# Forward pass of a network of mixing and feed-forward layers

A Trainium2 kernel in Tile, and a series of changes to it. Each change is traced through the code, then its result is given.

Activations are held feature-major as eight [128, 512] tiles. Weight chunks come in by sync DMA into three `raw` buffers and are split into a float32r high part on ScalarE and a low part on VectorE, with four buffers each; `dense` multiplies every block by three matmuls into one of eight PSUM banks, divided among the tags `d`, `s`, `t` and `o` as 3, 2, 2 and 1. The mixing phases are made of generator jobs which `pipeline` interleaves stage by stage, and norms of one phase are stepped between the matmuls of the next. In `stick`, scores stay in PSUM, their softplus is subtracted back through matmuls by `tri` and `neg1`, a matmul adds `smask`, and an exponential gives the weights. Tile derives slots and semaphores from the traced accesses, and `in_order` adds edges that fix the order on chosen engines.

## The inputs

The reference program's inputs, by name, type and shape:

~~~text
x: float32 [1, 512, 1024]
norm_mix_pre: float32 [2, 1024]
norm_mix_post: float32 [2, 1024]
norm_mlp_pre: float32 [2, 1024]
norm_mlp_post: float32 [2, 1024]
w_in: float32 [2, 1024, 3200]
attn_rel_bias: float32 [2, 6, 257]
conv_w: float32 [2, 31, 256]
conv_b: float32 [2, 256]
conv_ln_g: float32 [2, 256]
conv_ln_b: float32 [2, 256]
w_out: float32 [2, 1024, 1024]
w_up: float32 [2, 1024, 4096]
w_down: float32 [2, 4096, 1024]
ffn1_norm_2: float32 [2, 1024]
ffn1_w_gate_2: float32 [2, 1024, 2816]
ffn1_w_up_2: float32 [2, 1024, 2816]
ffn1_w_down_2: float32 [2, 2816, 1024]
mix_norm_2: float32 [2, 1024]
w_in_2: float32 [2, 1024, 2354]
mla_q_norm_2: float32 [2, 256]
mla_w_uq_2: float32 [2, 256, 576]
mla_kv_norm_2: float32 [2, 128]
mla_w_ukv_2: float32 [2, 128, 768]
nsa_gate_bias_2: float32 [2, 18]
nsa_cmp_pos_k_2: float32 [2, 32, 64]
nsa_cmp_w1_k_2: float32 [2, 2048, 128]
nsa_cmp_w2_k_2: float32 [2, 128, 64]
nsa_cmp_pos_v_2: float32 [2, 32, 64]
nsa_cmp_w1_v_2: float32 [2, 2048, 128]
nsa_cmp_w2_v_2: float32 [2, 128, 64]
w_out_2: float32 [2, 1024, 1024]
ffn2_norm_2: float32 [2, 1024]
ffn2_w_gate_2: float32 [2, 1024, 2816]
ffn2_w_up_2: float32 [2, 1024, 2816]
ffn2_w_down_2: float32 [2, 2816, 1024]
final_norm_2: float32 [1024]
~~~

## The kernel

This version passes the check below. Parts that the changes do not touch are left out, as marked.

~~~python
from contextlib import ExitStack, contextmanager
import numpy as np
import concourse.bacc as bacc
import concourse.bass as bass
import concourse.tile as tile
from concourse import mybir
from concourse.bass_utils import run_bass_kernel_spmd
from concourse.masks import make_identity
F32 = mybir.dt.float32
F32R = mybir.dt.float32r
I32 = mybir.dt.int32
AF = mybir.ActivationFunctionType
ALU = mybir.AluOpType
AX = mybir.AxisListType
PSUM = bass.MemoryType.PSUM
T = 512
D = 1024
KD = D // 128
NEG = -1e30
EPS = 1e-6
HALVES = ((0, 256), (256, 512))
FULL = ((0, 512),)
# ... lines 23 to 30 left out
RAW_BUFS = 3
W_BUFS = 4
AHEAD = 2
WARM = 9
SLOTS = 50
MIX1 = dict(b=6, v=8, c=2)
MIX2 = dict(b=6, v=4, w=4, c=2, x=1)
FFN = dict(a=26)
BANKS = dict(d=3, s=2, t=2, o=1)
LAGS = dict(rq=(1, 0, 2, 3), rk=(2, 1, 3, 2), conv=(0, 1, 0, 1), rg=(1, 2, 2, 1), ca=(0, 2, 1, 1), cg=(0, 2, 0, 2),
# ... lines 41 to 49 left out
CONV_STEP = 2
HEAD1 = 4
HEAD2 = 2
HEAD_STEPS = 2
CHAIN = 2
FACTOR_LAG = 4
# ... lines 56 to 70 left out
def _cols_w_in2():
    a = lambda n: np.arange(n)
    off = np.cumsum([0, 256, 128, 32, 384, 128, 128, 128, 128, 128, 128, 18, 256, 256, 256])
    cq, ckv, kr, nq, kc, vc, ks, vs, kw, vw, gate, sq, sk, sv = off[:14]
    c = {}
    c["cq", 0] = cq + a(128)
    c["cq", 1] = cq + 128 + a(128)
    c["ckv"] = ckv + a(128)
    misc = np.full(128, -1)
    misc[0:32] = kr + a(32)
    misc[32:64] = kr + np.concatenate([16 + a(16), a(16)])
    misc[96:114] = gate + a(18)
    c["misc"] = misc
    for p in range(3):
        c["nq", p] = nq + np.concatenate([64 * p + a(64), 64 * (3 + p) + a(64)])
    c["kc"] = kc + a(128)
    c["vc"] = vc + a(128)
    c["ks"] = ks + a(128)
    c["kw"] = kw + a(128)
    c["nv"] = np.concatenate([vs + a(128), vw + a(128)])
    c["sv"] = sv + a(256)
    for p in range(2):
# ... lines 93 to 96 left out
    def __init__(self):
        self.chunks, self.pos, self.seq = [], {}, []
# ... lines 99 to 107 left out
    def lin(self, name, l, kname, cols):
        self.add(((kname, l, k), len(cols), (name, l, np.arange(128 * k, 128 * k + 128), cols)) for k in range(KD))
class Blank:
    def __getattr__(self, name):
        return self
    def __call__(self, *args, **kwargs):
        return self
    __getitem__ = __enter__ = __call__
    def __exit__(self, *args):
        return False
PAIRS = [(p, h) for p in range(3) for h in range(2)]
JOBS = dict(
# ... lines 120 to 124 left out
def _order(kinds):
    todo = {k: iter(v) for k, v in JOBS.items()}
    return [(k,) + next(todo[k]) for k in kinds.split()]
# ... lines 128 to 139 left out
    def down(key, name, l, part):
        p.add((key + (l, f, o), 128, (name, l, rr(f), rr(o))) for o in range(8) for f in range(*part))
# ... lines 142 to 194 left out
VEC = {}
def _vec_cols():
    n = 0
    def put(key, cols):
        nonlocal n
        VEC[key] = (n, cols)
        n += cols
# ... lines 202 to 216 left out
NVEC = _vec_cols()
def _pack_vec(inp):
    v = np.zeros((128, NVEC), np.float32)
    def put(key, a):
        o, n = VEC[key]
        v[:, o:o + n] = a
    for l in range(2):
        for nm in ("norm_mix_pre", "norm_mix_post", "norm_mlp_pre", "norm_mlp_post",
                   "ffn1_norm_2", "mix_norm_2", "ffn2_norm_2"):
            put((nm, l), inp[nm][l].reshape(8, 128).T)
        put(("conv_w", l), inp["conv_w"][l].reshape(31, 2, 128).transpose(2, 1, 0).reshape(128, 62))
        for nm in ("conv_b", "conv_ln_g", "conv_ln_b"):
            put((nm, l), inp[nm][l].reshape(2, 128).T)
        put(("mla_q_norm_2", l), inp["mla_q_norm_2"][l].reshape(2, 128).T)
        put(("mla_kv_norm_2", l), inp["mla_kv_norm_2"][l].reshape(1, 128).T)
        o, _ = VEC["nsa_gate_bias_2", l]
        v[96:114, o] = inp["nsa_gate_bias_2"][l]
        for nm in "kv":
            pe = inp[f"nsa_cmp_pos_{nm}_2"][l]
            put((f"pos_{nm}", l), np.concatenate([pe[0:16].T, pe[16:32].T], axis=0))
    o, n = VEC["final_norm_2", 0]
    v[:, o:o + n] = inp["final_norm_2"].reshape(8, 128).T
    return v
def _bias_master(rel_bias):
# ... lines 241 to 246 left out
def _tables():
# ... lines 248 to 266 left out
    tabs["ret"] = ret
    def rope(rot):
        h = rot // 2
        fr = (f(500000.0) ** (-np.arange(h, dtype=f) / f(h))).astype(f)
        a = (pos[None, :] * fr[:, None]).astype(f).astype(np.float64)
        return np.concatenate([np.cos(a)] * 2, 0), np.concatenate([-np.sin(a), np.sin(a)], 0)
    c, s = rope(16)
    nc_, ns = np.ones((128, T)), np.zeros((128, T))
    for g in range(2):
        nc_[64 * g:64 * g + 16] = c
        ns[64 * g:64 * g + 16] = s
    c, s = rope(32)
    tabs["rope"] = np.stack([nc_, ns, np.concatenate([c, s, c, s], 0)])
    q = np.arange(128)[:, None]
    k = np.arange(512)[None, :]
    tabs["causal"] = np.where(k - 384 > q, -NEG, 0.0)
    qq = np.arange(T).reshape(4, 128).T[:, :, None, None]
    b = np.arange(32)[None, None, None, :]
    ok = (16 * b + 31 <= qq) & (b < 31)
    tabs["cmpm"] = np.broadcast_to(np.where(ok, 0.0, -NEG), (128, 4, 6, 32)).reshape(128, 768)
    tabs["cmpv"] = (np.arange(T).reshape(4, 128).T >= 31).astype(f)
    return {k: np.ascontiguousarray(v, dtype=f) for k, v in tabs.items()}
CONSTS = ("ident", "one1", "m256", "m64", "tri", "neg1", "identr", "smask", "vec", "cmpv")
class Normed:
    def __init__(self, prog):
        self.hi, self.lo = ([prog.R(n) for _ in range(KD)] for n in ("hh", "hl"))
        self.rb, self.rt = prog.S(s="rb"), prog.SM("rt")
class Prog:
    def __init__(self, nc, tc, es, A, out, plan):
        self.nc, self.tc, self.A, self.out, self.plan = nc, tc, A, out, plan
        P = lambda n, b, **k: es.enter_context(tc.tile_pool(name=n, bufs=b, **k))
        self.cst = P("cst", 1)
        self.small = P("small", 24)
        self.rawp = P("raw", RAW_BUFS)
        self.wp = P("wts", W_BUFS)
        self.slots = P("s", SLOTS)
        self.dram = P("dram", 8, space=bass.MemoryType.DRAM)
        self.pools = {}
        self.ps = {t: P("ps_" + t, b, space=PSUM) for t, b in BANKS.items()}
        self.n = 0
        self.turn = 0
        self.pending, self.after = iter(()), iter(())
        self.eng = ENG0
        self.cur, self.loaded, self.live = -1, 0, {}
        self.asked, self.raws = 0, {}
        self.record = not plan.seq
        if not self.record:
            self.consts()
        else:
            self.__dict__.update(dict.fromkeys(CONSTS, nc))
            self.ones = dict.fromkeys((1024, 256, 128), nc)
    def phase(self, name, **bufs):
        es = ExitStack()
        self.pools = {t: es.enter_context(self.tc.tile_pool(name=self.nm(name + t), bufs=b)) for t, b in bufs.items()}
        return es
    def nm(self, s):
        self.n += 1
        return f"{s}_{self.n}"
    def S(self, dt=F32, s="t"):
        return self.slots.tile([128, 512], dt, tag="s", name=self.nm(s))
    def R(self, s="r"):
        return self.S(F32R, s)
    def AR(self, s="a"):
        return self.pools["a"].tile([128, 512], F32R, tag="a", name=self.nm(s))
    def big(self, dt=F32, s="big"):
        return self.pools["b"].tile([128, 1280], dt, tag="b", name=self.nm(s))
    def V(self, s="v"):
        return self.pools["v"].tile([128, 384], F32, tag="v", name=self.nm(s))
    def W(self, s="w"):
        return self.pools["w"].tile([128, 256], F32, tag="w", name=self.nm(s))
    def SM(self, s="sm"):
        return self.small.tile([128, 32], F32, tag="sm", name=self.nm(s))
    def bank(self, t, w):
        return self.ps[t].tile([128, w], F32, tag=t, name=self.nm("p" + t))
    def pd(self, w=512):
        return self.bank("d", w)
    def psc(self, w=512):
        return self.bank("s", w)
    def ptr(self, w=512):
        return self.bank("t", w)
    def po(self, w=512):
        return self.bank("o", w)
    def pf(self, w=512):
        turns = "".join(t * b for t, b in BANKS.items())
        self.turn = (self.turn + 1) % len(turns)
        return self.bank(turns[self.turn], w)
    @contextmanager
    def in_order(self, last, names):
# ... lines 355 to 357 left out
        seen = self.nc.cur_bb.bb.instructions
        n, engines = len(seen), [getattr(mybir.EngineType, e) for e in names.split()]
        yield
        for i in list(seen[n:]):
            if i.engine not in engines:
                continue
            if i.engine in last:
                self.tc.add_manual_dep(i, last[i.engine], mybir.DependencyInfo(
                    mybir.DependencyClass.NoSync, mybir.DependencyReason.DATA), reason="in_order")
            last[i.engine] = i.name
    def consts(self):
        nc, A = self.nc, self.A
        def c(nm, shape, dt=F32):
            return self.cst.tile(shape, dt, tag=nm, name=nm)
        self.ident = c("ident", [128, 128])
        make_identity(nc, self.ident)
        self.ones = {}
        for d in (1024, 256, 128):
            self.ones[d] = c(f"ones{d}", [128, 1])
            nc.vector.memset(self.ones[d], 1.0 / d)
        self.one1 = c("one1", [128, 1])
        nc.vector.memset(self.one1, 1.0)
        self.m256 = c("m256", [128, 128])
        nc.vector.memset(self.m256, 1.0 / 256)
        self.m64 = c("m64", [128, 128])
        nc.vector.memset(self.m64, 0.0)
        nc.vector.memset(self.m64[0:64, 0:64], 1.0 / 64)
        nc.vector.memset(self.m64[64:128, 64:128], 1.0 / 64)
        self.tri = c("tri", [128, 128], F32R)
        nc.gpsimd.memset(self.tri.bitcast(F32), -1.0)
        nc.gpsimd.affine_select(self.tri, self.tri, pattern=[[-1, 128]], compare_op=ALU.is_ge,
                                fill=0.0, base=0, channel_multiplier=1)
        self.neg1 = c("neg1", [128, 128], F32R)
        nc.gpsimd.memset(self.neg1.bitcast(F32), -1.0)
        self.identr = c("identr", [128, 128], F32R)
        nc.vector.tensor_copy(self.identr, self.ident)
        self.smask = c("smask", [128, 128], F32R)
        nc.gpsimd.memset(self.smask.bitcast(F32), NEG)
        nc.gpsimd.affine_select(self.smask, self.smask, pattern=[[-1, 128]], compare_op=ALU.is_ge,
                                fill=0.0, base=0, channel_multiplier=1)
        nc.scalar.activation(c("warm", [128, 1]), self.one1, AF.Copy)
        ps = self.po(128)
        for _ in range(WARM):
            nc.tensor.matmul(ps, self.m256, self.m256, start=True, stop=True)
        self.vec = c("vec", [128, NVEC])
        self.cmpv = c("cmpv", [128, 4])
    def late_consts(self):
        if not self.record:
            self.nc.sync.dma_start(self.cmpv, self.A["cmpv"])
    def v(self, key, l, j=0, n=1):
        o, _ = VEC[key, l]
        return self.vec[:, o + j:o + j + n]
# ... lines 410 to 419 left out
    def fetch_raw(self, end):
        seq = self.plan.seq
        while self.asked < min(end, len(seq)):
# ... lines 423 to 425 left out
            raw = self.raws[i] = self.rawp.tile([128, 1024], F32, tag="raw", name=self.nm("raw"))
            self.nc.sync.dma_start(raw[:, :n], self.A["w"][i][:, :n])
    def fetch(self, end):
        nc, seq = self.nc, self.plan.seq
        while self.loaded < min(end, len(seq)):
            i = seq[self.loaded]
            self.loaded += 1
            self.fetch_raw(self.loaded)
            raw = self.raws.pop(i)
            n = self.plan.chunks[i][0]
            h = self.wp.tile([128, 1024], F32R, tag="wh", name=self.nm("wh"))
            lo = self.wp.tile([128, 1024], F32R, tag="wl", name=self.nm("wl"))
            nc.scalar.activation(h[:, :n], raw[:, :n], AF.Copy)
            eng = nc.gpsimd if self.eng["wlo"] == "g" else nc.vector
            eng.tensor_tensor(lo[:, :n], raw[:, :n], h[:, :n].bitcast(F32), op=ALU.subtract)
            self.live[i] = (h, lo, raw)
    def blk(self, key):
        c, o, w = self.plan.pos[key]
        h, lo, _ = self.chunk(c)
        return h[:, o:o + w], lo[:, o:o + w]
    def blk_raw(self, key):
        c, o, w = self.plan.pos[key]
        return self.chunk(c)[2][:, o:o + w]
    def dense(self, ps, keys, rh, rl, t0=0, t1=512, first=True, last=True):
        mm, n = self.nc.tensor.matmul, len(keys)
        for j, key in enumerate(keys):
            h, lo = self.blk(key)
            mm(ps, h, rh[j][:, t0:t1], start=first and j == 0, stop=False)
            mm(ps, h, rl[j][:, t0:t1], start=False, stop=False)
            mm(ps, lo, rh[j][:, t0:t1], start=False, stop=last and j == n - 1)
    def lin(self, name, l, hd, bank=None):
        ps = (bank or self.pd)()
        self.dense(ps, [(name, l, k) for k in range(KD)], hd.hi, hd.lo)
        return ps
    def lin_tok(self, name, l, hd, width, tt, banks, sink):
        mm = self.nc.tensor.matmul
        ps = {t: b(width) for t, b in zip(tt, banks)}
        for k in range(KD):
            wh, wl = self.blk((name, l, k))
            for t in tt:
                s = slice(128 * t, 128 * t + 128)
                mm(ps[t], hd.hi[k][:, s], wh, start=k == 0, stop=False)
                mm(ps[t], hd.lo[k][:, s], wh, start=False, stop=False)
                mm(ps[t], hd.hi[k][:, s], wl, start=False, stop=k == KD - 1)
            self.step()
        def end():
            for t in tt:
                sink(t, ps[t], hd.rt[:, t:t + 1])
        return end
    def scaled(self, ps, hd, s="sc"):
        t = self.S(s=s)
        self.nc.vector.tensor_tensor(t, ps, hd.rb, op=ALU.mult)
        return t
    def open_mix(self, tok, names, l, hd, sink, halves):
        name, width = tok
        ps, ends = [self.pd() for _ in names], []
        for t0, t1 in HALVES if halves else FULL:
            ends.append(self.lin_tok(name, l, hd, width, range(t0 // 128, t1 // 128),
                                     (self.psc, self.pd) if halves and t0 == 0 else (self.psc, self.ptr) * 2, sink))
            for p, nm in zip(ps, names):
                self.dense(p[:, t0:t1], [(nm, l, k) for k in range(KD)], hd.hi, hd.lo, t0, t1)
                self.step()
            self.drain()
        for end in ends:
            end()
        return ps
    def copy(self, kind, dst, src, scale=None):
        nc, e = self.nc, self.eng[kind]
        if e == "a":
            nc.scalar.activation(dst, src, AF.Identity, scale=1.0 if scale is None else scale)
        elif scale is None:
            (nc.vector if e == "v" else nc.gpsimd).tensor_copy(dst, src)
        else:
            (nc.vector if e == "v" else nc.gpsimd).tensor_scalar(dst, src, scale, None, op0=ALU.mult)
    def hi(self, dst, src, scale=1.0):
        self.nc.scalar.activation(dst, src, AF.Copy, scale=scale)
    def lo(self, dst, src, hi, scale=None):
        if scale is None:
            self.nc.vector.tensor_tensor(dst, src, hi.bitcast(F32), op=ALU.subtract)
        else:
            self.nc.vector.scalar_tensor_tensor(dst, src, scale, hi.bitcast(F32), op0=ALU.mult, op1=ALU.subtract)
    def split(self, src, scale=None, s="sp"):
        h, l = self.R(s + "h"), self.R(s + "l")
        self.hi(h, src, 1.0 if scale is None else scale)
        self.lo(l, src, h, scale)
        return h, l
    def movings(self, src, scale=None):
# ... lines 513 to 521 left out
        return out
    def qk(self, ps, st, mv, c, stop=True):
        m, lo = mv
        self.nc.tensor.matmul(ps, st, m[:, c], start=True, stop=False)
        self.nc.tensor.matmul(ps, st, lo[:, c], start=False, stop=stop)
    def still(self, src, half, scale=None):
        a, b = slice(64 * half, 64 * half + 64), slice(64 - 64 * half, 128 - 64 * half)
        s = self.R("st")
        self.hi(s[a], src[a], 1.0 if scale is None else scale)
        self.lo(s[b], src[a], s[a], scale)
        return s
# ... lines 533 to 544 left out
    def bcast_rows(self, y, nt, g, bank=None):
        nc = self.nc
        rb = (bank or self.ptr)(nt * 128)
        if g > 1:
            bt = self.S(s="bt")
            nc.vector.tensor_copy(
                bt[:, :nt * 128].rearrange("p (n r) -> p n r", n=nt * g),
                y.rearrange("p (n o) -> p n o", o=1).to_broadcast([128, nt * g, 128 // g]))
        for t in range(nt):
            s = slice(128 * t, 128 * t + 128)
            nc.tensor.transpose(rb[:, s], bt[:, s] if g > 1 else y[:, t:t + 1].to_broadcast([128, 128]), self.ident)
        return rb
    def mean_rstd(self, accs, d, t0=0, t1=512, bank=None):
# ... lines 558 to 563 left out
        return self.rstd(pc, nt)
    def rms_bcast(self, accs, d, t0=0, t1=512, bank=None):
        return self.bcast_rows(self.mean_rstd(accs, d, t0, t1, bank), (t1 - t0) // 128, 1, bank)
    def add_sq(self, acc, x, first):
        nc = self.nc
        if first:
            nc.scalar.activation(acc, x, AF.Square)
            return
        t = self.S(s="sq")
        w = t[:, :acc.shape[-1]]
        nc.scalar.activation(w, x, AF.Square)
        nc.vector.tensor_tensor(acc, acc, w, op=ALU.add)
    def gained(self, x, g, hd, k, t0=0, t1=512):
        s, g = slice(t0, t1), g[:, k:k + 1]
        self.nc.scalar.activation(hd.hi[k][:, s], x[:, s], AF.Identity, scale=g)
        self.nc.vector.scalar_tensor_tensor(hd.lo[k][:, s], x[:, s], g, hd.hi[k][:, s].bitcast(F32),
                                            op0=ALU.mult, op1=ALU.subtract)
# ... lines 581 to 588 left out
    def factor(self, hd, accs):
        for _ in self.factor_parts(hd, accs):
            pass
    def softmax(self, scores, master, gate=None, negated=True):
        nc = self.nc
        st = self.SM("st")
        P = self.big(s="P")
        P = [P[:, o:o + 128 * (qt + 1)] for qt, o in enumerate((0, 128, 384, 768))]
        for qt in range(4):
            n = 128 * (qt + 1)
            if qt != 1:
                bank, o = self.psc(), 0
            ps = bank[:, o:o + n]
            o += n
            scores(qt, ps)
            p = P[qt]
            m = st[:, qt:qt + 1]
            if negated:
                nc.vector.tensor_tensor_reduce(p, ps, master[:, 512 - n:512], 1.0, 3.0e38,
                                               op0=ALU.add, op1=ALU.min, accum_out=m)
            else:
                nc.vector.tensor_tensor_reduce(p, ps, master[:, 512 - n:512], 1.0, -3.0e38,
                                               op0=ALU.add, op1=ALU.max, accum_out=m)
                nc.vector.tensor_scalar(m, m, -1.0, None, op0=ALU.mult)
            nc.scalar.activation(p[:, :n], p[:, :n], AF.Exp, bias=m, scale=-1.0 if negated else 1.0,
                                 accum_out=st[:, 4 + qt:5 + qt])
        yield
        r = st[:, 8:12]
        nc.vector.reciprocal(r, st[:, 4:8])
        if gate is not None:
            nc.vector.tensor_tensor(r, r, gate, op=ALU.mult)
        for qt in range(4):
            self.copy(f"nm{qt}", P[qt], P[qt], r[:, qt:qt + 1])
        return self.transpose_p(P)
    KOFF = (0, 512, 896, 1152)
    def key_parts(self, t):
        return [t[:, o:o + 512 - 128 * kt] for kt, o in enumerate(self.KOFF)]
# ... lines 626 to 637 left out
    def pipeline(self, jobs):
        going = []
        def advance():
            for entry in list(going):
                kind, job, stage, wait = entry
                if wait:
                    entry[3] -= 1
                elif next(job, self) is self:
                    going.remove(entry)
                else:
                    entry[2:] = stage + 1, (LAGS.get(kind, ()) + (0,) * 32)[stage + 1]
        for kind, job in jobs:
            advance()
            next(job)
            going.append([kind, job, 0, (LAGS.get(kind, ()) + (0,))[0]])
        while going:
            advance()
    def pv(self, po, v, o, pts, start=True, stop=True):
        for kt in range(4):
            for i, pt in enumerate(pts):
# ... lines 658 to 660 left out
    def mix1(self, l, hd, halves):
        nc, A = self.nc, self.A
        mm = nc.tensor.matmul
        mix = {}
        rv, av = {}, {}
        def v_sink(dst):
            def sink(t, ps, r):
                dst[t] = self.V("v")
                self.copy("av", dst[t], ps, r)
            return sink
        def centred(t, ps, r):
            v_sink(rv)(t, ps, r)
            v, m = rv[t].rearrange("p (h d) -> p h d", d=64), self.SM("vm")[:, 0:6]
            nc.vector.tensor_reduce(m, v, axis=AX.X, op=ALU.add)
            nc.vector.scalar_tensor_tensor(v, m.rearrange("p (h o) -> p h o", o=1).to_broadcast([128, 6, 64]), -1.0 / 64,
                                           v, op0=ALU.mult, op1=ALU.add)
        def rotated(nm, p):
            ps = opened.pop(nm) if p == 0 else self.lin(("w_in", nm, p), l, hd)
            j = 2 * (nm == "rk")
            raw, sw, ct, sn = self.scaled(ps, hd), self.S(s="sw"), self.S(s="ct"), self.S(s="sn")
            for a, b in ((0, 32), (32, 0), (64, 96), (96, 64)):
                nc.sync.dma_start(sw[a:a + 32], raw[b:b + 32])
            nc.sync.dma_start(ct, A["ret"][p, j])
            nc.sync.dma_start(sn, A["ret"][p, j + 1])
            yield
            nc.vector.tensor_tensor(raw, raw, ct, op=ALU.mult)
            nc.vector.tensor_tensor(sw, sw, sn, op=ALU.mult)
            nc.vector.tensor_tensor(raw, raw, sw, op=ALU.add)
            if nm == "rq":
                rot["q", p] = self.movings(raw)
            else:
                rot["k", p] = [self.still(raw, i) for i in range(2)]
        rot, ys, pts = {}, {}, {}
        def retention(p, half):
# ... lines 695 to 705 left out
            for kt in range(4):
                nc.gpsimd.affine_select(pt[kt][:, 0:128], pt[kt][:, 0:128], pattern=[[1, 128]],
                                        compare_op=ALU.is_ge, fill=0.0, base=0, channel_multiplier=-1)
            pts[p, half] = pt
            yield
            if half == 0:
                return
            po = self.po()
            self.pv(po, rv, 128 * p, [pts.pop((p, i)) for i in range(2)])
            y = ys[p] = self.S(s="y")
            self.copy("y", y, po)
            yield
            sq = self.S(s="sq")
            nc.scalar.activation(sq, y, AF.Square)
            yield
            pc = self.ptr(8)
            for t in range(4):
                mm(pc[:, 2 * t:2 * t + 2], sq[:, 128 * t:128 * t + 128], self.m64[:, 0:128:64], start=True, stop=True)
            rb = self.bcast_rows(self.rstd(pc, 8), 4, 2)
            nc.vector.tensor_tensor(y, y, rb, op=ALU.mult)
        def gate_ret(p):
            ps = self.lin(("w_in", "rg", p), l, hd)
# ... lines 728 to 741 left out
        def conv_in(p):
            ps = self.lin(("w_in", "ca", p), l, hd)
            y = cy[p] = self.pools["c"].tile([128, 544], F32, tag="cy", name=self.nm("cy"))
# ... lines 745 to 783 left out
        def values():
            self.lin_tok(("w_in", "av"), l, hd, 384, range(4), (self.pd, self.pd, self.psc, self.ptr), v_sink(av))()
            yield
        aq, ak = {}, {}
        def att_q(p):
            ps = self.lin(("w_in", "aq", p), l, hd)
            ps = self.scaled(ps, hd)
            aq[p] = [self.still(ps, i, 0.125) for i in range(2)]
            yield
        def att_k(p):
            ps = self.lin(("w_in", "ak", p), l, hd)
            ak[p] = self.movings(self.scaled(ps, hd))
            yield
# ... lines 797 to 800 left out
            def scores(qt, ps):
                self.qk(ps, q[:, 128 * qt:128 * qt + 128], k, slice(0, 128 * (qt + 1)))
# ... lines 803 to 810 left out
        def out(o):
            ps = self.pd()
            self.dense(ps, [("wo1", l, k, o) for k in WOUT1_A], [mix[k][0] for k in WOUT1_A],
                       [mix[k][1] for k in WOUT1_A])
            f.append(self.S(s="f"))
            nc.scalar.activation(f[o], ps, AF.Copy)
            yield
        opened = dict(zip(("rq", "rk"), self.open_mix((("w_in", "rv"), 384), [("w_in", "rq", 0), ("w_in", "rk", 0)],
                                                      l, hd, centred, halves)))
        kinds = dict(rq=lambda p: rotated("rq", p), rk=lambda p: rotated("rk", p), cg=conv_gate, ca=conv_in,
                     ret=retention, conv=conv, rg=gate_ret, av=values, aq=att_q, ak=att_k, att=attention, wo=out)
        self.pipeline((job[0], kinds[job[0]](*job[1:])) for job in ORDER1)
        return mix, f
    def tail(self, keys_of, rh, rl, sink, done, halves):
        for t0, t1 in HALVES if halves else FULL:
            for i, o in enumerate(range(8) if t0 == 0 else reversed(range(8))):
                ps = self.pf(t1 - t0)
                self.dense(ps, keys_of(o), rh, rl, t0, t1)
# ... lines 829 to 834 left out
    def step(self):
        next(self.pending, None)
    def drain(self):
        for _ in self.pending:
            pass
        self.pending, self.after = self.after, iter(())
    def post_norm1(self, xs, f, g_post, g_next, late):
        nc = self.nc
        acc, last, acc2, hd = self.S(s="acc"), self.S(s="last"), self.S(s="acc2"), Normed(self)
        def sink(i, o, ps, t0, t1):
            s = slice(t0, t1)
            nc.vector.tensor_tensor(f[o][:, s], ps, f[o][:, s], op=ALU.add)
            if i < 7:
                self.add_sq(acc[:, s], f[o][:, s], i == 0)
            else:
                nc.scalar.activation(last[:, s], f[o][:, s], AF.Square)
        def done(t0, t1):
            s = slice(t0, t1)
            y = self.mean_rstd([acc, last], 1024, t0, t1)
            yield
            yield
            rb = self.bcast_rows(y, (t1 - t0) // 128, 1)
            yield
            for o in range(8):
                nc.vector.scalar_tensor_tensor(f[o][:, s], f[o][:, s], g_post[:, o:o + 1], rb,
                                               op0=ALU.mult, op1=ALU.mult)
                nc.vector.tensor_tensor(xs[o][:, s], xs[o][:, s], f[o][:, s], op=ALU.add)
                self.gained(xs[o], g_next, hd, o, t0, t1)
                if not late:
                    self.add_sq(acc2[:, s], xs[o][:, s], o == 0)
                if o % CHAIN == CHAIN - 1:
                    yield
            for o in range(8 if late else 0):
                self.add_sq(acc2[:, s], xs[o][:, s], o == 0)
                if o % 4 == 3:
                    yield
            if t1 == 512:
                self.after = self.factor_parts(hd, [acc2], FACTOR_LAG)
        return sink, done, hd
    def residual2(self, xs, scale, g_next, final=False):
        nc = self.nc
        acc = self.S(s="acc")
        last = self.S(s="last") if final else None
        hd = None if final else Normed(self)
        def sink(i, o, ps, t0, t1):
            s = slice(t0, t1)
            nc.vector.scalar_tensor_tensor(xs[o][:, s], ps, scale, xs[o][:, s], op0=ALU.mult, op1=ALU.add)
            if not final:
                self.gained(xs[o], g_next, hd, o, t0, t1)
            if final and i == 7:
                nc.scalar.activation(last[:, s], xs[o][:, s], AF.Square)
            else:
                self.add_sq(acc[:, s], xs[o][:, s], i == 0)
        def done(t0, t1):
            s = slice(t0, t1)
            if not final:
                self.factor(hd, [acc])
                return
            rb = self.rms_bcast([acc, last], 1024, t0, t1)
            yield
            for k in range(KD):
                t = self.S(s="out")
                nc.vector.scalar_tensor_tensor(t[:, s], xs[k][:, s], g_next[:, k:k + 1], rb,
                                               op0=ALU.mult, op1=ALU.mult)
                nc.sync.dma_start(self.out[k][:, s], t[:, s])
                yield
        return sink, done, hd
    def ffn(self, parts, head, names, l, hd, evict, partial):
        act = {}
        n = len(parts)
        def up(i):
            self.act = self.R if i == n - 1 else self.AR
            todo = list(range(*parts[i]))
            first = todo[:head] if i == 0 else []
            banks = {(nm, f): self.pf() for f in first for nm in names}
            if first:
                for b, ps in banks.items():
                    self.dense(ps[:, 0:256], [(b, l, k) for k in range(KD)], hd.hi, hd.lo, 0, 256)
                    for _ in range(HEAD_STEPS):
                        self.step()
                self.drain()
                for k in range(KD):
                    for b, ps in banks.items():
                        self.dense(ps[:, 256:512], [(b, l, k)], hd.hi[k:], hd.lo[k:], 256, 512, k == 0, k == KD - 1)
                    self.step()
                self.drain()
            for f in todo:
                act[f] = evict(*[banks[nm, f] if f in first else self.lin((nm, f), l, hd, bank=self.pf)
                                 for nm in names])
        def down(i, last=False):
            fs = range(*parts[i])
            args = (lambda o: [(("d", names[0]), l, f, o) for f in fs]), [act[f][0] for f in fs], [act[f][1] for f in fs]
# ... lines 927 to 937 left out
        return down(n - 1, True)
    def layer1(self, l, xs, hd, g_after, halves):
        nc = self.nc
        with self.phase("mixa", **MIX1):
# ... lines 942 to 967 left out
        return after
    def ffn2(self, i, l, xs, hd, g_after, head, final=False):
        nc = self.nc
        def evict(pg, pu):
# ... lines 972 to 979 left out
        def partial(_, o, ps):
            nc.vector.scalar_tensor_tensor(xs[o], ps, 0.5, xs[o], op0=ALU.mult, op1=ALU.add)
        with self.phase("ffnb", **FFN):
            self.eng = ENG0
            args = self.ffn(PARTS2, head, [f"g{i}", f"u{i}"], l, hd, evict, partial)
            sink, done, after = self.residual2(xs, 0.5, g_after, final)
            self.tail(*args, sink, done, final)
        return after
    def mix2(self, l, hd, xs, kept):
        nc = self.nc
        mix, sv, nx, cx = {}, {}, {}, {}
        opened = {p: {} for p in range(2)}
        opened[0] = dict(zip("kq", self.open_mix((("w_in_2", "sv"), 256), [("w_in_2", "sbk", 0), ("w_in_2", "sbq", 0)],
                                                 l, hd, self.values_to(sv), False)))
        for nm in "kq":
            self.stick_side(opened[0], nm, hd)
        def stick_in(nm, p):
            opened[p][nm[2]] = self.lin(("w_in_2", nm, p), l, hd)
            self.stick_side(opened[p], nm[2], hd)
            yield
        def values():
            nx["v"] = {}
            self.lin_tok(("w_in_2", "nv"), l, hd, 256, range(4), (self.pd, self.pd, self.psc, self.ptr),
                         self.values_to(nx["v"]))()
            yield
# ... lines 1005 to 1026 left out
    def values_to(self, dst):
        def sink(t, ps, r):
            dst[t] = self.W("v")
            self.copy("sv", dst[t], ps, r)
        return sink
    def stick_side(self, opened, nm, hd):
        ps = self.scaled(opened[nm], hd)
        opened[nm] = [self.still(ps, half) for half in range(2)] if nm == "k" else self.movings(ps, 0.125)
    def stick(self, hd, mix, sv, p, opened):
        nc = self.nc
        mm = nc.tensor.matmul
        ks, qs = opened["k"], opened["q"]
        sp = [[self.key_parts(self.big(F32R, "sp")) for _ in "hl"] for _ in range(2)]
        def first(kt):
            n, zs = 512 - 128 * kt, []
            for half in range(2):
                ps = (self.psc, self.ptr)[half]()
                z = ps[:, :n]
                self.qk(z, ks[half][:, 128 * kt:128 * kt + 128], qs[half], slice(128 * kt, 512))
                e = self.S(s="e")[:, :n]
                i = nc.scalar.activation(e, z, AF.Abs)
                if p == 0 and kt == 3 and half == 0:
                    with self.tc.issue_after(i.ins):
                        i = nc.scalar.preload_act_table_set("natural_log_exp_and_others")
                    with self.tc.issue_after(i.ins):
                        nc.scalar.activation(e, e, AF.Exp, scale=-1.0)
                else:
                    nc.scalar.activation(e, e, AF.Exp, scale=-1.0)
                nc.scalar.activation(e, e, AF.Ln, bias=self.one1)
                nc.vector.scalar_tensor_tensor(e, z, 0.0, e, op0=ALU.max, op1=ALU.add)
                nc.gpsimd.affine_select(e[:, 0:128], e[:, 0:128], pattern=[[1, 128]], compare_op=ALU.is_gt,
                                        fill=0.0, base=0, channel_multiplier=-1)
                h, lo = sp[half][0][kt], sp[half][1][kt]
                self.copy("sph", h, e)
                self.lo(lo, e, h)
                zs.append(ps)
            return zs
        def second(kt, zs):
            n = 512 - 128 * kt
            for half, ps in enumerate(zs):
                for j in range(3, kt - 1, -1):
                    w = self.tri if j == kt else self.neg1
                    for t in sp[half]:
                        mm(ps[:, 128 * (j - kt):n], w, t[j], start=False, stop=False, skip_group_check=True)
                mm(ps[:, 0:128], self.identr, self.smask, start=False, stop=True, skip_group_check=True)
                a[kt, half] = self.S(s="a")[:, :n]
                self.last_exp = nc.scalar.activation(a[kt, half], ps[:, :n], AF.Exp)
        def third(kt):
            if kt == 3:
                a["po"] = self.po()
            po = a["po"]
            for half in range(2):
                r = slice(64 * half, 64 * half + 64)
                o = 128 * p + 64 * half
                mm(po[r, 128 * kt:512], sv[kt][:, o:o + 64], a.pop((kt, half)), start=kt == 3, stop=kt == 0,
                   skip_group_check=True)
        a, zs = {}, first(3)
        for kt in (2, 1, 0):
# ... lines 1085 to 1115 left out
    def misc(self, l, hd, cx):
        nc, A = self.nc, self.A
        rope = cx["rope"] = self.S(s="rope")
        nc.sync.dma_start(rope, A["rope"][2])
        master = cx["master"] = self.S(s="causal")
        nc.sync.dma_start(master, A["causal"])
        ps = self.scaled(self.lin(("w_in_2", "misc"), l, hd), hd)
        kp, kpl = cx["kp"] = self.R("kp"), self.R("kpl")
        t1, t2 = self.S(s="t1"), self.S(s="t2")
        nc.vector.tensor_tensor(t1[64:96], ps[0:32], rope[0:32], op=ALU.mult)
        nc.vector.tensor_tensor(t2[64:96], ps[32:64], rope[32:64], op=ALU.mult)
        hb = self.SM("hb")
        nc.vector.tensor_scalar(hb[:, 0:1], self.v("nsa_gate_bias_2", l), 0.5, None, op0=ALU.mult)
        gt = self.S(s="gt")
        with self.tc.issue_after(self.last_exp.ins):
            nc.scalar.activation(gt, ps, AF.Tanh, bias=hb[:, 0:1], scale=0.5)
        nc.vector.tensor_tensor(t1[64:96], t1[64:96], t2[64:96], op=ALU.add)
        self.hi(kp[64:96], t1[64:96])
        self.lo(kpl[64:96], t1[64:96], kp[64:96])
        yield
        pgt = self.ptr()
        for t in range(4):
            s = slice(128 * t, 128 * t + 128)
            nc.tensor.transpose(pgt[:, s], gt[:, s], self.ident)
        cx["gates"] = self.pools["c"].tile([128, 4, 18], F32, tag="gates", name=self.nm("gates"))
        nc.vector.tensor_scalar(cx["gates"], pgt.rearrange("p (t c) -> p t c", t=4)[:, :, 96:114], 0.5, 0.5,
                                op0=ALU.mult, op1=ALU.add)
    def mla_values(self, l, cx):
        mm = self.nc.tensor.matmul
        ckv = cx["ckv"][0]
        v = cx["v"] = []
        wh, wl = self.blk(("ukv_v", l))
        for t in range(4):
            ps = self.pd(384)
            s = slice(128 * t, 128 * t + 128)
            mm(ps, ckv[0][:, s], wh, start=True, stop=False)
            mm(ps, ckv[1][:, s], wh, start=False, stop=False)
            mm(ps, ckv[0][:, s], wl, start=False, stop=True)
            v.append(self.V("v"))
            self.copy("uv", v[t], ps)
        cx["k"] = {}
        yield
    def mla_head(self, l, cx, mix, hh):
# ... lines 1159 to 1162 left out
        if half == 0:
            pk = self.pd()
            self.dense(pk, [("ukv_k", l, p)], [cx["ckv"][0][0]], [cx["ckv"][0][1]])
            for i in range(2):
                h, lo = self.R("kh"), self.R("kl")
                r = slice(64 * i, 64 * i + 64)
                self.hi(h[0:64], pk[r])
                self.lo(lo[0:64], pk[r], h[0:64])
                for t, kp in zip((h, lo), cx["kp"]):
                    nc.sync.dma_start(t[64:96].bitcast(F32), kp[64:96].bitcast(F32))
                cx["k"][2 * p + i] = h, lo
        kh, kl = cx["k"].pop(hh)
        pq = self.pd()
        self.dense(pq, [("uq", l, hh, k) for k in range(2)], [c[0] for c in cq], [c[1] for c in cq])
        qh, ql = self.R("qh"), self.R("ql")
        t1, t2 = self.S(s="t1"), self.S(s="t2")
        nc.scalar.activation(t1[0:64], pq[0:64], AF.Copy)
        nc.vector.tensor_tensor(t1[64:96], pq[64:96], rope[64:96], op=ALU.mult)
        nc.vector.tensor_tensor(t2[64:96], pq[96:128], rope[96:128], op=ALU.mult)
        nc.vector.tensor_tensor(t1[64:96], t1[64:96], t2[64:96], op=ALU.add)
        scale = -(96 ** -0.5)
        self.hi(qh[0:96], t1[0:96], scale)
        self.lo(ql[0:96], t1[0:96], qh[0:96], scale)
        yield
        def scores(qt, ps):
            n, s = 128 * (qt + 1), slice(128 * qt, 128 * qt + 128)
            mm(ps, qh[0:96, s], kh[0:96, :n], start=True, stop=False)
            mm(ps, qh[0:96, s], kl[0:96, :n], start=False, stop=False)
            mm(ps, ql[0:96, s], kh[0:96, :n], start=False, stop=True)
        cx["pt", half] = yield from self.softmax(scores, cx["master"])
        yield
        if half == 0:
# ... lines 1195 to 1198 left out
    def nsa_in(self, l, hd, nx, nm, p=None):
# ... lines 1200 to 1226 left out
        else:
# ... lines 1228 to 1230 left out
            x = nx["x"][nm[0]] = self.pools["x"].tile([128, 2, 2, 512], F32R, tag="x", name=self.nm("xs"))
# ... lines 1232 to 1348 left out
        def scores(qt, ps):
            self.qk(ps, q[:, 128 * qt:128 * qt + 128], k, slice(0, 128 * (qt + 1)))
# ... lines 1351 to 1361 left out
    def layer2(self, l, xs, hd, g_after, final):
        nc = self.nc
        hd = self.ffn2(1, l, xs, hd, self.v("mix_norm_2", l, 0, 8), 0 if l else HEAD2)
        with self.phase("mixb", **MIX2):
            self.eng = ENG2
            kept = []
            for t in xs:
                kept.append(self.dram.tile([128, 512], F32, tag="xd", name=self.nm("xd")))
# ... lines 1370 to 1379 left out
        def load(k, t0, t1):
            nc.sync.dma_start(xs[k][:, t0:t1], self.A["x"][k][:, t0:t1])
        def use(k, t0, t1):
            self.gained(xs[k], g, hd, k, t0, t1)
            self.add_sq(acc[:, t0:t1], xs[k][:, t0:t1], k == 0)
# ... lines 1385 to 1420 left out
def kernel(**inputs):
# ... lines 1422 to 1425 left out
    A = {k: nc.dram_tensor(f"in_{k}", v.shape, mybir.dt.from_np(v.dtype), kind="ExternalInput").ap()
         for k, v in arrays.items()}
    out = nc.dram_tensor("out", (KD, 128, T), F32, kind="ExternalOutput").ap()
# ... lines 1429 to 1434 left out
~~~

## The check

Each version is built for the chip and then run in the instruction-level simulator with its race detector on. The run must end, and the outputs must be finite and agree with the reference within bounds. A version can fail by a data race (a PSUM bank conflict among them), a semaphore race, a deadlock, NaN or inf, wrong values, a read of memory that it has not written, or a refusal by the build. The simulator fills memory that was never written with NaN and refuses most reads of bytes that still belong to an earlier tile. Tile gives a tile its slot at its first write; tiles of one tag take their slots in the order in which the code first writes them, while other ready work may be reordered; a deadlock over slots is found when the kernel is built.

## Change 1, to the kernel above

This one passes the check and is taken as given; a later change starts from it.

~~~diff
--- before.py
+++ after.py
@@ -309,6 +309,7 @@
         self.eng = ENG0
         self.cur, self.loaded, self.live = -1, 0, {}
         self.asked, self.raws = 0, {}
+        self.los, self.tiles = [], []
         self.record = not plan.seq
         if not self.record:
             self.consts()
@@ -365,6 +366,12 @@
                 self.tc.add_manual_dep(i, last[i.engine], mybir.DependencyInfo(
                     mybir.DependencyClass.NoSync, mybir.DependencyReason.DATA), reason="in_order")
             last[i.engine] = i.name
+    def part_first(self, first, tiles, pairs):
+        if self.record or not tiles:
+            return
+        for j, o in pairs:
+            self.tc.add_manual_dep(tiles[o].ins, self.los[first + j].ins.name, mybir.DependencyInfo(
+                mybir.DependencyClass.NoSync, mybir.DependencyReason.DATA), reason="part_first")
     def consts(self):
         nc, A = self.nc, self.A
         def c(nm, shape, dt=F32):
@@ -437,7 +444,7 @@
             lo = self.wp.tile([128, 1024], F32R, tag="wl", name=self.nm("wl"))
             nc.scalar.activation(h[:, :n], raw[:, :n], AF.Copy)
             eng = nc.gpsimd if self.eng["wlo"] == "g" else nc.vector
-            eng.tensor_tensor(lo[:, :n], raw[:, :n], h[:, :n].bitcast(F32), op=ALU.subtract)
+            self.los.append(eng.tensor_tensor(lo[:, :n], raw[:, :n], h[:, :n].bitcast(F32), op=ALU.subtract))
             self.live[i] = (h, lo, raw)
     def blk(self, key):
         c, o, w = self.plan.pos[key]
@@ -480,8 +487,10 @@
         name, width = tok
         ps, ends = [self.pd() for _ in names], []
         for t0, t1 in HALVES if halves else FULL:
+            first, made, self.tiles = self.cur + 1, self.tiles, []
             ends.append(self.lin_tok(name, l, hd, width, range(t0 // 128, t1 // 128),
                                      (self.psc, self.pd) if halves and t0 == 0 else (self.psc, self.ptr) * 2, sink))
+            self.part_first(first, made, ((0, 2), (1, 4), (2, 6)))
             for p, nm in zip(ps, names):
                 self.dense(p[:, t0:t1], [(nm, l, k) for k in range(KD)], hd.hi, hd.lo, t0, t1)
                 self.step()
@@ -855,9 +864,10 @@
             yield
             rb = self.bcast_rows(y, (t1 - t0) // 128, 1)
             yield
+            self.tiles = []
             for o in range(8):
-                nc.vector.scalar_tensor_tensor(f[o][:, s], f[o][:, s], g_post[:, o:o + 1], rb,
-                                               op0=ALU.mult, op1=ALU.mult)
+                self.tiles.append(nc.vector.scalar_tensor_tensor(f[o][:, s], f[o][:, s], g_post[:, o:o + 1], rb,
+                                                                 op0=ALU.mult, op1=ALU.mult))
                 nc.vector.tensor_tensor(xs[o][:, s], xs[o][:, s], f[o][:, s], op=ALU.add)
                 self.gained(xs[o], g_next, hd, o, t0, t1)
                 if not late:
@@ -908,11 +918,14 @@
             first = todo[:head] if i == 0 else []
             banks = {(nm, f): self.pf() for f in first for nm in names}
             if first:
+                start, made, self.tiles = self.cur + 1, self.tiles, []
                 for b, ps in banks.items():
                     self.dense(ps[:, 0:256], [(b, l, k) for k in range(KD)], hd.hi, hd.lo, 0, 256)
                     for _ in range(HEAD_STEPS):
                         self.step()
+                self.part_first(start, made, ((0, 2),))
                 self.drain()
+                self.tiles = []
                 for k in range(KD):
                     for b, ps in banks.items():
                         self.dense(ps[:, 256:512], [(b, l, k)], hd.hi[k:], hd.lo[k:], 256, 512, k == 0, k == KD - 1)
~~~

## Change 2, to the kernel above

~~~diff
--- before.py
+++ after.py
@@ -874,23 +874,19 @@
     def residual2(self, xs, scale, g_next, final=False):
         nc = self.nc
         acc = self.S(s="acc")
-        last = self.S(s="last") if final else None
         hd = None if final else Normed(self)
         def sink(i, o, ps, t0, t1):
             s = slice(t0, t1)
             nc.vector.scalar_tensor_tensor(xs[o][:, s], ps, scale, xs[o][:, s], op0=ALU.mult, op1=ALU.add)
             if not final:
                 self.gained(xs[o], g_next, hd, o, t0, t1)
-            if final and i == 7:
-                nc.scalar.activation(last[:, s], xs[o][:, s], AF.Square)
-            else:
-                self.add_sq(acc[:, s], xs[o][:, s], i == 0)
+            self.add_sq(acc[:, s], xs[o][:, s], i == 0)
         def done(t0, t1):
             s = slice(t0, t1)
             if not final:
                 self.factor(hd, [acc])
                 return
-            rb = self.rms_bcast([acc, last], 1024, t0, t1)
+            rb = self.rms_bcast([acc], 1024, t0, t1)
             yield
             for k in range(KD):
                 t = self.S(s="out")
~~~

The change drops the `last` tile from `residual2`, so in the final pass the eighth square is added into `acc` and `rms_bcast` receives `[acc]` alone. Two things are to be checked: whether `acc[:, s]` holds all eight squares of its half before `mean_rstd` reads it, and whether the extra `sq` tile taken by `add_sq` finds a slot in the order of tag `s`.

`tail` enumerates eight blocks for each range, and in the last pass `self.tail(*args, sink, done, final)` cuts the columns by `HALVES`. At `i == 0` `add_sq` writes `acc[:, s]` with a Square; for `i` from 1 to 7 it squares into `sq` and adds that into `acc[:, s]`, so each half collects 1 + 7 = 8 squares. In the kernel above, `last[:, s]` has its only write at `i == 7`, and `rms_bcast` already reads it, so that read is traced behind the eighth `sink`. The eighth add now stands at that same point, and Tile's read-after-write tracking orders the read behind it. The divisor argument remains `1024`.

Tag `s` has `SLOTS = 50`. `last` took one slot at the eighth `sink` of the first half and kept it until the second half was read. Each eighth `sq` takes one slot at a point where `last` took or held one. Its only reader is the add that follows, which needs no further slot, so the count never rises.

Verdict: it passes the check.

Result: the version passed the check.

## Change 3, on top of change 2

~~~diff
--- before.py
+++ after.py
@@ -715,6 +715,9 @@
             y = ys[p] = self.S(s="y")
             self.copy("y", y, po)
             yield
+            mu = self.ptr()
+            mm(mu, self.m64, y, start=True, stop=True)
+            nc.vector.tensor_tensor(y, y, mu, op=ALU.subtract)
             sq = self.S(s="sq")
             nc.scalar.activation(sq, y, AF.Square)
             yield
~~~

The change makes `retention` compute the per-head mean of `y` with a matmul by `m64` into a `ptr` bank and subtract it before squaring, while `centred` stays. Two things are to be checked: whether subtracting `mu` leaves the value of `y` that the reference expects, and whether the two `t` banks can serve `mu`, `pc` and `rb` along with the other jobs in the pipeline.

`centred` adds to each head's 64 columns of `rv[t]` their sum times `-1.0 / 64`. `pv` contracts those values over key tokens, so `y` is linear in them, with one head on each 64 partitions, as the later `self.m64[:, 0:128:64]` also assumes. Summing `y` over a head's 64 rows therefore sums centred values for every key and gives zero up to rounding. `self.m64` holds 1/64 inside two 64 by 64 blocks and 0.0 outside, so `mu` is that mean on every row. The subtraction leaves `y` as it was.

`BANKS` gives `t` two banks. `mu` is 512 fp32 columns, one whole 2 KiB bank. Its only reader is the subtraction on the next line, with no `yield` between; besides `mu` that line needs only `y`, which was copied from a bank of tag `o`. `pc` and `rb` are taken a stage later, are two tiles, and are read in that stage. No stage is added, so `LAGS` counts as before, and the other printed `ptr` users in `mix1`, `open_mix` and `values`, empty their banks through their sinks.

Verdict: it passes the check.

Result: the version passed the check.

## Change 4, on top of change 1

~~~diff
--- before.py
+++ after.py
@@ -77,9 +77,9 @@
     c["cq", 1] = cq + 128 + a(128)
     c["ckv"] = ckv + a(128)
     misc = np.full(128, -1)
-    misc[0:32] = kr + a(32)
-    misc[32:64] = kr + np.concatenate([16 + a(16), a(16)])
-    misc[96:114] = gate + a(18)
+    misc[0:18] = gate + a(18)
+    misc[64:96] = kr + a(32)
+    misc[96:128] = kr + np.concatenate([16 + a(16), a(16)])
     c["misc"] = misc
     for p in range(3):
         c["nq", p] = nq + np.concatenate([64 * p + a(64), 64 * (3 + p) + a(64)])
@@ -230,7 +230,7 @@
         put(("mla_q_norm_2", l), inp["mla_q_norm_2"][l].reshape(2, 128).T)
         put(("mla_kv_norm_2", l), inp["mla_kv_norm_2"][l].reshape(1, 128).T)
         o, _ = VEC["nsa_gate_bias_2", l]
-        v[96:114, o] = inp["nsa_gate_bias_2"][l]
+        v[0:18, o] = inp["nsa_gate_bias_2"][l]
         for nm in "kv":
             pe = inp[f"nsa_cmp_pos_{nm}_2"][l]
             put((f"pos_{nm}", l), np.concatenate([pe[0:16].T, pe[16:32].T], axis=0))
@@ -1067,8 +1067,6 @@
                     nc.scalar.activation(e, e, AF.Exp, scale=-1.0)
                 nc.scalar.activation(e, e, AF.Ln, bias=self.one1)
                 nc.vector.scalar_tensor_tensor(e, z, 0.0, e, op0=ALU.max, op1=ALU.add)
-                nc.gpsimd.affine_select(e[:, 0:128], e[:, 0:128], pattern=[[1, 128]], compare_op=ALU.is_gt,
-                                        fill=0.0, base=0, channel_multiplier=-1)
                 h, lo = sp[half][0][kt], sp[half][1][kt]
                 self.copy("sph", h, e)
                 self.lo(lo, e, h)
@@ -1079,9 +1077,8 @@
             for half, ps in enumerate(zs):
                 for j in range(3, kt - 1, -1):
                     w = self.tri if j == kt else self.neg1
-                    for t in sp[half]:
-                        mm(ps[:, 128 * (j - kt):n], w, t[j], start=False, stop=False, skip_group_check=True)
-                mm(ps[:, 0:128], self.identr, self.smask, start=False, stop=True, skip_group_check=True)
+                    for i, t in enumerate(sp[half]):
+                        mm(ps[:, 128 * (j - kt):n], w, t[j], start=False, stop=j == kt and i == 1, skip_group_check=True)
                 a[kt, half] = self.S(s="a")[:, :n]
                 self.last_exp = nc.scalar.activation(a[kt, half], ps[:, :n], AF.Exp)
         def third(kt):
@@ -1135,8 +1132,8 @@
         ps = self.scaled(self.lin(("w_in_2", "misc"), l, hd), hd)
         kp, kpl = cx["kp"] = self.R("kp"), self.R("kpl")
         t1, t2 = self.S(s="t1"), self.S(s="t2")
-        nc.vector.tensor_tensor(t1[64:96], ps[0:32], rope[0:32], op=ALU.mult)
-        nc.vector.tensor_tensor(t2[64:96], ps[32:64], rope[32:64], op=ALU.mult)
+        nc.vector.tensor_tensor(t1[64:96], ps[64:96], rope[64:96], op=ALU.mult)
+        nc.vector.tensor_tensor(t2[64:96], ps[96:128], rope[96:128], op=ALU.mult)
         hb = self.SM("hb")
         nc.vector.tensor_scalar(hb[:, 0:1], self.v("nsa_gate_bias_2", l), 0.5, None, op0=ALU.mult)
         gt = self.S(s="gt")
@@ -1145,13 +1142,15 @@
         nc.vector.tensor_tensor(t1[64:96], t1[64:96], t2[64:96], op=ALU.add)
         self.hi(kp[64:96], t1[64:96])
         self.lo(kpl[64:96], t1[64:96], kp[64:96])
+        for t in (kp, kpl):
+            nc.sync.dma_start(t[96:128].bitcast(F32), t[64:96].bitcast(F32))
         yield
         pgt = self.ptr()
         for t in range(4):
             s = slice(128 * t, 128 * t + 128)
             nc.tensor.transpose(pgt[:, s], gt[:, s], self.ident)
         cx["gates"] = self.pools["c"].tile([128, 4, 18], F32, tag="gates", name=self.nm("gates"))
-        nc.vector.tensor_scalar(cx["gates"], pgt.rearrange("p (t c) -> p t c", t=4)[:, :, 96:114], 0.5, 0.5,
+        nc.vector.tensor_scalar(cx["gates"], pgt.rearrange("p (t c) -> p t c", t=4)[:, :, 0:18], 0.5, 0.5,
                                 op0=ALU.mult, op1=ALU.add)
     def mla_values(self, l, cx):
         mm = self.nc.tensor.matmul
@@ -1182,26 +1181,23 @@
                 self.hi(h[0:64], pk[r])
                 self.lo(lo[0:64], pk[r], h[0:64])
                 for t, kp in zip((h, lo), cx["kp"]):
-                    nc.sync.dma_start(t[64:96].bitcast(F32), kp[64:96].bitcast(F32))
+                    nc.sync.dma_start(t[64:128].bitcast(F32), kp[64:128].bitcast(F32))
                 cx["k"][2 * p + i] = h, lo
         kh, kl = cx["k"].pop(hh)
         pq = self.pd()
         self.dense(pq, [("uq", l, hh, k) for k in range(2)], [c[0] for c in cq], [c[1] for c in cq])
         qh, ql = self.R("qh"), self.R("ql")
-        t1, t2 = self.S(s="t1"), self.S(s="t2")
-        nc.scalar.activation(t1[0:64], pq[0:64], AF.Copy)
-        nc.vector.tensor_tensor(t1[64:96], pq[64:96], rope[64:96], op=ALU.mult)
-        nc.vector.tensor_tensor(t2[64:96], pq[96:128], rope[96:128], op=ALU.mult)
-        nc.vector.tensor_tensor(t1[64:96], t1[64:96], t2[64:96], op=ALU.add)
+        t = self.S(s="t1")
+        nc.vector.tensor_tensor(t, pq, rope, op=ALU.mult)
         scale = -(96 ** -0.5)
-        self.hi(qh[0:96], t1[0:96], scale)
-        self.lo(ql[0:96], t1[0:96], qh[0:96], scale)
+        self.hi(qh, t, scale)
+        self.lo(ql, t, qh, scale)
         yield
         def scores(qt, ps):
             n, s = 128 * (qt + 1), slice(128 * qt, 128 * qt + 128)
-            mm(ps, qh[0:96, s], kh[0:96, :n], start=True, stop=False)
-            mm(ps, qh[0:96, s], kl[0:96, :n], start=False, stop=False)
-            mm(ps, ql[0:96, s], kh[0:96, :n], start=False, stop=True)
+            mm(ps, qh[:, s], kh[:, :n], start=True, stop=False)
+            mm(ps, qh[:, s], kl[:, :n], start=False, stop=False)
+            mm(ps, ql[:, s], kh[:, :n], start=False, stop=True)
         cx["pt", half] = yield from self.softmax(scores, cx["master"])
         yield
         if half == 0:
~~~

The change rearranges the `misc` columns, widens the MLA query and key work to 128 partitions, and removes the `affine_select` in `first` and the `smask` matmul in `second`. Two things are to be checked: whether rows 0 to 63 of `rope` suit the whole-tile product with `pq`, and whether the diagonal blocks in `stick` are still masked in `e` and in `a[kt, half]`.

`tabs["rope"]` stacks `np.concatenate([c, s, c, s], 0)` as its third table, and `misc` loads `A["rope"][2]`. Rows 0 to 31 are therefore cosines and rows 32 to 63 signed sines. The version it starts from copied `pq[0:64]` unrotated. `nc.vector.tensor_tensor(t, pq, rope, op=ALU.mult)` now multiplies those 64 content rows too, while `kh[0:64]` stays unrotated. Each MLA score sums q·rope·k where q·k belongs. Rows 64 to 127 are right: the rotated key is stored twice, and cosine and sine products add in the contraction.

In `first` the diagonal block of `e` keeps its softplus for all 128 × 128 entries. In `second`, `tri` then subtracts terms of keys at or after the query from the earlier keys' exponents. With no `smask` term, an entry with key >= query becomes exp(z minus a sum holding its own softplus), which is positive, and `third` multiplies it with `sv[kt]`. Later tokens leak into earlier ones.

Every exponent stays at or below 0, so nothing becomes infinite and neither fault stops the run. Both meet at the comparison of the output, which is wrong.

Verdict: it gives wrong values.

Result: the version gave wrong values.

~~~text
output 0 (1, 512, 1024): relative error 5.240e-01 (under 2e-2 is asked for); farthest at (0, 170, 623): 17.550518035888672 for -4.004339694976807
~~~

## Change 5, on top of change 2

This one passes the check and is taken as given; later changes start from it.

~~~diff
--- before.py
+++ after.py
@@ -987,8 +987,6 @@
         opened = {p: {} for p in range(2)}
         opened[0] = dict(zip("kq", self.open_mix((("w_in_2", "sv"), 256), [("w_in_2", "sbk", 0), ("w_in_2", "sbq", 0)],
                                                  l, hd, self.values_to(sv), False)))
-        for nm in "kq":
-            self.stick_side(opened[0], nm, hd)
         def stick_in(nm, p):
             opened[p][nm[2]] = self.lin(("w_in_2", nm, p), l, hd)
             self.stick_side(opened[p], nm[2], hd)
@@ -1031,6 +1029,9 @@
     def stick(self, hd, mix, sv, p, opened):
         nc = self.nc
         mm = nc.tensor.matmul
+        if p == 0:
+            self.stick_side(opened, "k", hd)
+            self.stick_side(opened, "q", hd)
         ks, qs = opened["k"], opened["q"]
         sp = [[self.key_parts(self.big(F32R, "sp")) for _ in "hl"] for _ in range(2)]
         def first(kt):
~~~

## Change 6, on top of change 5

~~~diff
--- before.py
+++ after.py
@@ -668,12 +668,6 @@
                 dst[t] = self.V("v")
                 self.copy("av", dst[t], ps, r)
             return sink
-        def centred(t, ps, r):
-            v_sink(rv)(t, ps, r)
-            v, m = rv[t].rearrange("p (h d) -> p h d", d=64), self.SM("vm")[:, 0:6]
-            nc.vector.tensor_reduce(m, v, axis=AX.X, op=ALU.add)
-            nc.vector.scalar_tensor_tensor(v, m.rearrange("p (h o) -> p h o", o=1).to_broadcast([128, 6, 64]), -1.0 / 64,
-                                           v, op0=ALU.mult, op1=ALU.add)
         def rotated(nm, p):
             ps = opened.pop(nm) if p == 0 else self.lin(("w_in", nm, p), l, hd)
             j = 2 * (nm == "rk")
@@ -715,6 +709,9 @@
             y = ys[p] = self.S(s="y")
             self.copy("y", y, po)
             yield
+            mu = self.ptr()
+            mm(mu, self.m64, y, start=True, stop=True)
+            nc.vector.tensor_tensor(y, y, mu, op=ALU.subtract)
             sq = self.S(s="sq")
             nc.scalar.activation(sq, y, AF.Square)
             yield
@@ -816,7 +813,7 @@
             nc.scalar.activation(f[o], ps, AF.Copy)
             yield
         opened = dict(zip(("rq", "rk"), self.open_mix((("w_in", "rv"), 384), [("w_in", "rq", 0), ("w_in", "rk", 0)],
-                                                      l, hd, centred, halves)))
+                                                      l, hd, v_sink(rv), halves)))
         kinds = dict(rq=lambda p: rotated("rq", p), rk=lambda p: rotated("rk", p), cg=conv_gate, ca=conv_in,
                      ret=retention, conv=conv, rg=gate_ret, av=values, aq=att_q, ak=att_k, att=attention, wo=out)
         self.pipeline((job[0], kinds[job[0]](*job[1:])) for job in ORDER1)
~~~

The change deletes `centred`, so that `rv` holds uncentred values, and has `retention` subtract from `y` a per-head mean that a matmul by `m64` puts in `mu`. Two things are to be checked: whether centring `y` over the 64 partitions of each head equals centring the values before `pv`, and whether the `ptr` bank of `mu` is released in time for `pc` and `rb`.

`po` holds, for each of two heads, 64 partitions of value features by 512 queries; `pv` sums over keys the value `rv` times a weight that does not depend on the feature. The mean over a head's 64 features of that sum equals the weighted sum of each key's feature mean. Subtracting it from `y` gives the same result as subtracting each key's mean from `rv` first. `mm(mu, self.m64, y, ...)` forms it: `m64` has 1/64 within each 64-row block and 0.0 across blocks. The Square and the final multiply both come after the subtraction and see the centred `y`.

`mu` takes one of the two `t` banks, and 512 fp32 fill exactly its 2 KiB. The next line reads it on VectorE with `y` in SBUF, so a single tensor input is in PSUM, as the Trainium skill's page "PSUM — Partial Sum Buffer" requires. Its data are ready once the matmul is done. `pc` and `rb` are first written after two further lines and a `yield`, so freeing `mu` depends on neither, and both banks can serve that stage.

Verdict: it passes the check.

Result: the version passed the check.
